# A change to a kernel

A Trainium2 kernel in raw Bass. Each change is traced through the code before it is run; then its result is given, and at the end why.

## The inputs

From the reference program:

~~~python
D_MODEL = 1024
BATCH = 1
SEQ = 512
DEPTH = 1
CHUNK = 64
Q_BLOCK = 128
SB_HEADS = 8
SB_HEAD_DIM = 64
SB_WIDTH = SB_HEADS * SB_HEAD_DIM
SSM_WIDTH = D_MODEL // 2
SSM_GROUP = 16
SSM_GROUPS = SSM_WIDTH // SSM_GROUP
SSM_STATE = 64
DT_MIN = 1e-3
DT_MAX = 1e-1
FFN_HIDDEN = ((8 * D_MODEL // 3 + 255) // 256) * 256
IN_SPLITS = (SB_WIDTH, 2 * SB_WIDTH, 3 * SB_WIDTH, 3 * SB_WIDTH + SSM_WIDTH,
             3 * SB_WIDTH + SSM_WIDTH + D_MODEL)
IN_COLS = 3 * SB_WIDTH + SSM_WIDTH + 2 * D_MODEL
N_MOD = 6
DEEPNORM_ALPHA = (2 * DEPTH) ** 0.25
DEEPNORM_BETA = (8 * DEPTH) ** -0.25
LN_EPS = 1e-5
_first_inputs = first_inputs
_narrow_inputs = first_inputs
DEPTH_2 = 2
GLA_HEADS = 4
GLA_DK = 64
GLA_DV = 128
GLA_GATE_RANK = 16
GLA_GATE_TAU = 16.0
GLA_CHUNK = 64
DSA_HEADS = 8
DSA_HD = 64
IDX_HEADS = 4
IDX_HD = 64
TOPK_MAX = 256
ROPE_THETA = 500000.0
ROPE_FRAC_DIV = 4
SGU_CHUNK = 128
SGU_GROUPS = 8
SGU_WIDTH = D_MODEL
D_FF = 2816
CONV_W = 3
EPS = 1e-6
def setup_inputs(seed=0):
    out = dict(first_inputs(seed))
    for name, value in second_inputs(seed + 1).items():
        if name != "x":
            out[name + "_2"] = value
    for name, value in third_inputs(seed + 2).items():
        if name != "x":
            out[name + "_3"] = value
    return out
def setup_inputs(seed=0):
    import zlib
    import numpy as np
    out = dict(_drawn_inputs(seed))
    spreads = {}
    factors = {'attn_norm_2': 2.774,
     'gla_head_g_2': 5.246,
     'sgu_norm_2': 14.853,
     'ffn_norm_2': 6.357,
     'ffn_conv_b_2': 5.734}
    for name, (base, spread) in spreads.items():
        noise = np.random.default_rng([zlib.crc32(name.encode()), seed]).standard_normal(out[name].shape)
        drawn = base * np.exp(spread * noise) if base else spread * noise
        out[name] = __import__('jax').numpy.asarray(drawn.astype(out[name].dtype))
    for name, factor in factors.items():
        out[name] = (out[name] * factor).astype(out[name].dtype)
    return out
~~~

## The kernel

This version passes the check below. Parts that the changes do not touch are left out, as marked.

~~~python
import math
from contextlib import ExitStack
import numpy as np
import concourse.bass as bass
from concourse import mybir
F32 = mybir.dt.float32
F32R = mybir.dt.float32r
I32 = mybir.dt.int32
ALU = mybir.AluOpType
ACT = mybir.ActivationFunctionType
AXX = mybir.AxisListType.X
P = 128
T = 512
# ... lines 14 to 43 left out
    parts, at = [], 0
# ... lines 45 to 83 left out
        self.handle, self.base, self.total = handle, 0, 0
    def up(self):
        self.total += 1
        return self.handle, 1
    def at(self, k):
        return self.handle, self.base + k
# ... lines 90 to 94 left out
def build_program(nc, a, out, debug=None, blocks=(1, 2, 3)):
    ctx = ExitStack()
    with ctx:
        def sbuf(name, shape, dt=F32):
            return ctx.enter_context(nc.sbuf_tensor(name, shape, dt))
        signals = {}
        def sig(name):
            if name not in signals:
                signals[name] = Signal(ctx.enter_context(nc.semaphore(name)))
            return signals[name]
        base_at = [nc.sbuf_base + (-nc.sbuf_base) % 64]
        def place(name, shape, dt=F32, at=None):
# ... lines 107 to 127 left out
        rows = place("rows", [P, 5, T])
        mod = place("mod", [P, 48])
        small = place("small", [P, 512])
        ps = ctx.enter_context(nc.psum_tensor("ps", [P, 8, 512], F32))
# ... lines 132 to 143 left out
        def parts(hi, lo, first=0):
# ... lines 145 to 248 left out
        def one_panel(sp, p, p_value, u):
# ... lines 250 to 252 left out
            for dst, src in info["g"].panels[info["j"]](u, info["slot"]):
                sp.dma_start(dst, src).then_inc(panel_in[info["slot"]].handle, 16)
# ... lines 255 to 293 left out
        def split_hi(act, g, u, j):
            for jj in range(g.ppu):
# ... lines 296 to 303 left out
                nc.scalar.activation(w_hi[:, s, :], weights[:, s, :], ACT.Copy).then_inc(hi_ready.handle, 1)
# ... lines 305 to 317 left out
        def mm_gemm(pe, name, x, ready=None, beside=None):
            g = plan[name]
            nt = len(g.tiles)
            for k in ("tile_act", "tile_dve"):
                if g.base[k]:
                    pe.wait_ge(sig(k).handle, g.base[k])
# ... lines 324 to 332 left out
            def emit(u, j):
# ... lines 334 to 349 left out
                for t, tile in enumerate(g.tiles):
                    bank = bank_of(g, j, t)
                    if j * nt + t >= BANKS or not isinstance(u, int):
# ... lines 353 to 356 left out
                        pe.wait_ge(sig(k).handle, (u + (bu - j)) * rate + (g.base[k] + idx + 1))
# ... lines 358 to 381 left out
        def take(eng, name, signal, tiles, fn, split, extra=None, begun=False, beside=None):
            g = plan[name]
            def emit(u, j):
# ... lines 385 to 388 left out
                for t in range(len(g.tiles)):
                    if t in tiles:
                        eng.wait_ge(marks.handle, u * g.marks + (g.base["marks"] + (t + 1) * g.ppu))
# ... lines 392 to 403 left out
        def phase(last=None):
# ... lines 405 to 408 left out
        def stepper(eng, name):
            s = sig(name)
            def step(ins):
                ins.then_inc(*s.up())
                eng.wait_ge(s.handle, s.total)
                return ins
# ... lines 415 to 417 left out
        def bl(c, n):
            return c.rearrange("p (a b) -> p a b", b=1).broadcast_to([c.shape[0], c.shape[1], n])
        def small_row(i):
            return rows[:, i, :]
        class Norm:
# ... lines 423 to 475 left out
            def vector_tiles(self, dve):
                Y = self.dst if self.dst is not None else self.CEN
                cur = self.CEN if self.center else self.src
                def lower(k):
                    dve.wait_ge(*sig("upper_ready").at(k + 1))
                    hi, lo = self.split[0][:, k, :].bitcast(F32), self.split[1][:, k, :]
# ... lines 482 to 509 left out
            def scalar_tiles(self, act):
# ... lines 511 to 521 left out
                def upper(k):
                    act.wait_ge(*sig("affine_ready").at(k + 1))
                    nc.scalar.activation(self.split[0][:, k, :], Y[:, k, :], ACT.Copy).then_inc(*sig("upper_ready").up())
# ... lines 525 to 546 left out
        class Stats:
# ... lines 548 to 552 left out
            def tensor(self, pe, m):
                if self.center and m == 1:
                    pe.wait_ge(sig("tile_dve").handle, self.g.base["tile_dve"] + 1)
                    nc.tensor.matmul(ps[:, 4, :], const("ones"), X[:, 0, :], start=True, stop=True)\
                      .then_inc(*sig("shift_summed").up())
            def vector(self, dve, m):
                for k in [m - 1] + [m] * (m == self.tiles - 1):
                    if k < 0 or not self.center:
                        continue
                    dve.wait_ge(sig("tile_dve").handle, self.g.base["tile_dve"] + k + 1)
# ... lines 563 to 576 left out
            def scalar(self, act, m):
                for k in [m - 1] + [m] * (m == self.tiles - 1):
# ... lines 579 to 582 left out
                    else:
                        act.wait_ge(sig("tile_dve").handle, self.g.base["tile_dve"] + k + 1)
# ... lines 585 to 597 left out
        def split_phase(jobs, before=None):
            jobs = [(s_[:, k, :], h[:, k, :], l[:, k, :]) for s_, h, l in jobs for k in range(s_.shape[1])]
            with phase() as block:
                @block.scalar
                def _(act):
                    if before:
                        before[1](act)
                    for s_, h, _ in jobs:
                        nc.scalar.activation(h, s_, ACT.Copy).then_inc(*sig("upper_ready").up())
                @block.vector
                def _(dve):
                    if before:
                        before[0](dve)
                    for k, (s_, h, l) in enumerate(jobs):
                        dve.wait_ge(*sig("upper_ready").at(k + 1))
                        nc.vector.tensor_tensor(l, s_, h.bitcast(F32), ALU.subtract)
        def start():
            xtok = big(2).rearrange("p k t -> p (k t)").rearrange("p (a n) -> p a n", a=TT)
            stage = big(3).rearrange("p k t -> p (k t)")[:, 0:VTILES * P].rearrange("p (a n) -> p a n", a=VTILES)
            with phase() as block:
                pieces = []
                for name, rows_ in VECTORS:
                    src = a[name]
                    flat = src.rearrange(" ".join("abcd"[:len(src.shape)]) + " -> (" + " ".join("abcd"[:len(src.shape)]) + ")")
                    v = flat.rearrange("(r p) -> r p", p=P)
                    at, left, r0 = COLUMN[name], rows_, 0
                    while left:
# ... lines 625 to 641 left out
                def _(act):
                    act.wait_ge(*sig("stage_zero").at(1))
                    for tile, p0, m, src in pieces:
                        act.dma_start(stage[p0:p0 + m, tile, :], src).then_inc(sig("vectors").handle, 16)
                    act.wait_ge(panel_in[0].handle, panel_list[0]["filled"])
                    nc.scalar.activation(w_hi[:, 0, :], weights[:, 0, :], ACT.Copy).then_inc(hi_ready.handle, 1)
                @block.tensor
                def _(pe):
                    pe.wait_ge(sig("loaded").handle, 32)
                    for k in range(KT):
                        for i in range(TT):
                            last = nc.tensor.transpose(ps[:, k % 4, i * P:(i + 1) * P], xtok[:, i, k * P:(k + 1) * P], ident)
                        last.then_inc(*sig("turned").up())
# ... lines 655 to 659 left out
                    last.then_inc(*sig("turned").up())
                @block.vector
                def _(dve):
                    for k in range(KT):
                        dve.wait_ge(*sig("turned").at(k + 1))
                        nc.vector.tensor_copy(X[:, k, :], ps[:, k % 4, :]).then_inc(*sig("turned_out").up())
                    dve.wait_ge(*sig("turned").at(KT + 1))
                    nc.vector.tensor_copy(cols[:, :], ps[:, 4:6, :].rearrange("p a n -> p (a n)")[:, 0:VTILES * P])
                    for i in range(2):
                        nc.vector.memset(small[:, i:i + 1], 0.0).then_inc(sig("hidden_done").handle, 1)
                    dve.wait_ge(hi_ready.handle, 1)
                    nc.vector.tensor_tensor(w_lo[:, 0, :], weights[:, 0, :], w_hi[:, 0, :].bitcast(F32), ALU.subtract)\
                      .then_inc(lo_ready.handle, 1)
        def finish():
            otok = big(2).rearrange("p k t -> p (k t)").rearrange("p (a n) -> p a n", a=TT)
            with phase() as block:
                @block.tensor
                def _(pe):
                    for n in range(8):
# ... lines 679 to 684 left out
                        last.then_inc(*sig("turned").up())
                @block.vector
                def _(dve):
                    for n in range(8):
                        dve.wait_ge(*sig("turned").at(n + 1))
# ... lines 690 to 742 left out
        def to(view, func=ACT.Identity, first=0, bias=None, scale=1.0):
            def fn(u, t, bank, nt=None):
                m = u * fn.nt + (first + t)
                b = bias(m) if bias else 0.0
                return nc.scalar.activation(at_tile(view, m), ps[:, bank, :], func, bias=b, scale=scale)
# ... lines 748 to 753 left out
        def tjob(name, x, view, func=ACT.Identity):
            def fn(u, t, bank):
                return nc.scalar.activation(view[:, t, bass.ds(u * 256, 256)] if not isinstance(u, int)
# ... lines 757 to 767 left out
        def ffn_phase(tag, kind, norm, taps=None, tap_bias=None, gain=None, alpha=1.0, center=True):
            g, go = plan[tag + "_in"], plan[tag + "_out"]
            b = g.base
# ... lines 771 to 777 left out
            def buf(j, t):
                return rows[:, 2 * (j % 2) + t, :]
            with phase() as block:
# ... lines 781 to 790 left out
                def _(act):
                    norm.scalar_stats(act, lambda: split_hi(act, g, 0, 0))
                    norm.scalar_tiles(act)
                    def emit(u, j):
# ... lines 795 to 802 left out
                        else:
                            nt = 2 if kind == "conv" else 1
                            for t in range(nt):
                                act.wait_ge(marks.handle, u * 2 + (b["marks"] + t + 1))
                                m = u + HT * t
                                nc.scalar.activation(buf(j, t), ps[:, bank_of(g, j, t), :], ACT.Identity,
                                                     scale=taps(2, m), bias=tap_bias(m)).then_inc(sig("tap_act").handle, 1)
# ... lines 810 to 813 left out
                        nc.scalar.activation(at_tile(hid_hi, u), res, ACT.Copy).then_inc(sig("hid_hi").handle, 1)
# ... lines 815 to 817 left out
                def _(dve):
# ... lines 819 to 825 left out
                    def emit(u, j):
# ... lines 827 to 855 left out
                        nc.vector.tensor_tensor(at_tile(hid_lo, u), res, at_tile(hid_hi, u).bitcast(F32), ALU.subtract)\
# ... lines 857 to 865 left out
        def merge_job(name, x, gate, total=None):
            nt = len(plan[name].tiles)
            def fn(u, t, bank):
                m = u * nt + t
                first = nc.vector.tensor_tensor(gate[:, m, :], gate[:, m, :], ps[:, bank, :], ALU.mult)
                if total is None:
                    return first
                first.then_inc(*sig("merge_step").up())
                nc.vector.wait_ge(sig("merge_step").handle, sig("merge_step").total)
                return nc.vector.tensor_tensor(total[:, m, :], total[:, m, :], gate[:, m, :], ALU.add)
# ... lines 876 to 879 left out
        class FirstNorm(Norm):
# ... lines 881 to 884 left out
            def scalar_stats(self, act, beside=None):
                nc.scalar.activation(small[:, 0:8], cols[:, COLUMN["c"]:COLUMN["c"] + KT], ACT.Silu)\
# ... lines 887 to 900 left out
        ADA = [big_words(8, 0, 2048), rows[:, 0:4, :].rearrange("p k t -> p (k t)")]
        def ada_add(acc, w, k):
            c = small[:, k:k + 1]
# ... lines 904 to 911 left out
        def mod_bias(step, lo, hi):
            c = slice(lo * KT, hi * KT)
            b = COLUMN["b_ada"]
            step(nc.vector.tensor_tensor(mod[:, c], ps[:, 7, c], cols[:, b + lo * KT:b + hi * KT], ALU.add))
            for part in (1, 2, 4, 5):
                if lo <= part < hi:
# ... lines 918 to 946 left out
        def mod_col(part):
            def at(k):
                i = part * KT + k
                return mod[:, i:i + 1] if isinstance(i, int) else mod[:, bass.ds(i, 1)]
            return at
        def stick_breaking(QK, V, out_view):
            scale = 64 ** -0.5
# ... lines 954 to 959 left out
            with phase() as block:
# ... lines 961 to 1003 left out
                def _(act):
                    step = stepper(act, "act_step")
                    def soft(h):
# ... lines 1007 to 1011 left out
                        step(nc.scalar.activation(ex, ex, ACT.Exp, scale=-1.0))
                        nc.scalar.activation(ex, ex, ACT.Ln, bias=1.0).then_inc(*sig("soft_ready").up())
                    soft(0)
                    for h in range(8):
# ... lines 1016 to 1018 left out
                        nc.scalar.activation(EX[h % 3], LB[h % 2], ACT.Exp).then_inc(*sig("weight_ready").up())
                @block.vector
                def _(dve):
                    step = stepper(dve, "dve_step")
                    def scaled(h):
# ... lines 1024 to 1026 left out
                        nc.vector.tensor_scalar(OM[h % 3], Z[:, 0:CAUSAL], scale, None, ALU.mult)\
# ... lines 1028 to 1031 left out
                            last = nc.vector.tensor_tensor(d, d, const("before"), ALU.mult)
# ... lines 1033 to 1043 left out
                    for h in range(8):
                        lb, om = LB[h % 2], OM[h % 3]
                        dve.wait_ge(*sig("soft_ready").at(h + 1))
                        step(nc.vector.scalar_tensor_tensor(lb, om, 0.0, EX[h % 3], ALU.min, ALU.subtract))
                        step(nc.vector.tensor_tensor(om, lb, om, ALU.subtract))
# ... lines 1049 to 1060 left out
        def block1():
            c1 = lambda n: (lambda k: col(n, k))
# ... lines 1063 to 1081 left out
            products([merge_job("sb_up", ACTS, big(6)),
                      fjob("glu", parts(act_hi, act_lo, 4), GL, ACT.Sigmoid, bias=c1("b_glu"))])
# ... lines 1084 to 1093 left out
            normalize(X, KT, True, LN_EPS, c1("ln1_g"), c1("ln1_b"), dst=X, stats=True)
            ffn_phase("ffn1", "swiglu", Norm(X, KT, True, LN_EPS, mod_col(4), mod_col(3), split=(act_hi, act_lo)),
                      gain=mod_col(5))
            normalize(X, KT, True, LN_EPS, c1("ln2_g"), c1("ln2_b"), dst=X, stats=True)
        def s5(U, YS):
            L, NCH, NP = 8, T // 8, 16
            def words(i, at, n):
                return big_words(i, at, n)
# ... lines 1102 to 1108 stand in the diff
            rowsf = rows[:, 0:4, :].rearrange("p a n -> p (a n)")
            Cpad = rowsf[:, 0:1024].rearrange("p (r m g s) -> p r m g s", r=2, m=4, g=2)
            tA = rowsf[:, 1024:1536].rearrange("p (j c) -> p j c", j=NP)
            tB = rowsf[:, 1536:2048].rearrange("p (j c) -> p j c", j=NP)
            R = words(1, 0, 8192).rearrange("p (r j d c) -> p r j d c", r=2, j=NP, d=L)
            BB = words(3, 4608, 1024).rearrange("p (r j c) -> p r j c", r=2, j=NP)
# ... lines 1115 to 1123 stand in the diff
            ar, ai = cols[:, ab[0]:ab[0] + 16], cols[:, ab[1]:ab[1] + 16]
            PI2 = 2 * math.pi
            C1 = 6.28125
            C2 = float(np.float32(PI2 - C1) - np.float32(PI2 - C1) % np.float32(2.0 ** -21))
            C3 = float(np.float32(PI2 - C1 - C2))
            MAGIC = 1.5 * 2.0 ** 23
            UV = U.rearrange("p m (n l) -> p m n l", l=L)
            with phase() as block:
# ... lines 1132 to 1140 left out
                def _(dve):
# ... lines 1142 to 1147 left out
                    TS, TTT, STT = nc.vector.tensor_scalar, nc.vector.tensor_tensor, nc.vector.scalar_tensor_tensor
                    TTT(lr, ar, dt, ALU.mult)
                    step(TTT(li, ai, dt, ALU.mult))
                    step(TS(kq, li, 1.0 / PI2, MAGIC, ALU.mult, ALU.add))
                    step(TS(kq, kq, MAGIC, None, ALU.subtract))
                    for c in (C1, C2, C3):
                        step(STT(red if c != C1 else red, kq, -c, li if c == C1 else red, ALU.mult, ALU.add))
# ... lines 1155 to 1162 stand in the diff
                    step(TTT(den, t0, t1, ALU.add))
                    step(nc.vector.reciprocal(den, den))
                    step(TS(xr, Lr, 1.0, None, ALU.subtract))
                    step(TTT(t0, xr, ar, ALU.mult))
                    step(TTT(t1, Li, ai, ALU.mult))
                    step(TTT(t0, t0, t1, ALU.add))
                    step(TTT(fr, t0, den, ALU.mult))
                    step(TTT(t0, Li, ar, ALU.mult))
                    step(TTT(t1, xr, ai, ALU.mult))
                    step(TTT(t0, t0, t1, ALU.subtract))
                    step(TTT(fi, t0, den, ALU.mult))
                    for r in range(2):
                        for g in range(2):
                            step(TS(Cpad[:, r, :, g, :], Cnat[:, r], const(f"group{g}", 1), None, ALU.mult))
                    nc.vector.tensor_copy(s2, fr).then_inc(*sig("c_padded").up())
                    step(nc.vector.memset(R[:, :, :, 0, :], 0.0))
                    for g in range(2):
# ... lines 1180 to 1182 left out
                        FR, FI = bl(fr[q], 16), bl(fi[q], 16)
                        step(TTT(tA[q, :, 0:16], br, FR, ALU.mult))
                        step(TTT(tB[q, :, 0:16], bi, FI, ALU.mult))
                        step(TTT(R[q, 0, :, 0, c], tA[q, :, 0:16], tB[q, :, 0:16], ALU.subtract))
                        step(TTT(tA[q, :, 0:16], br, FI, ALU.mult))
                        step(TTT(tB[q, :, 0:16], bi, FR, ALU.mult))
                        step(TTT(R[q, 1, :, 0, c], tA[q, :, 0:16], tB[q, :, 0:16], ALU.add))
                    LR, LI = bl(Lr, 32), bl(Li, 32)
                    for d in range(1, L):
                        pr, pi = R[:, 0, :, d - 1, :], R[:, 1, :, d - 1, :]
                        step(TTT(tA, pr, LR, ALU.mult))
                        step(TTT(tB, pi, LI, ALU.mult))
                        step(TTT(R[:, 0, :, d, :], tA, tB, ALU.subtract))
                        step(TTT(tA, pr, LI, ALU.mult))
# ... lines 1197 to 1239 stand in the diff
                            dve.wait_ge(*sig("inside_done").at(m - 1))
                        for q in range(4):
                            w = slice(32 * q, 32 * q + 32)
                            last = nc.vector.tensor_copy(KB[w, m % 2, :, w],
                                                         ps[w, m % 2, 0:256].rearrange("p (d c) -> p d c", d=L))
                        last.then_inc(*sig("kernel_out").up())
                @block.scalar
                def _(act):
                    act.wait_ge(*sig("dt_turned").at(1))
# ... lines 1249 to 1254 stand in the diff
                        for q in range(4):
                            last = nc.scalar.activation(
                                US[32 * (d % 4):32 * (d % 4) + 32, d // 4].rearrange("p (m r) n -> p r m n", r=4)[:, q],
                                UV[32 * q:32 * q + 32, :, :, L - 1 - d], ACT.Copy)
                    last.then_inc(*sig("steps_stacked").up())
                    for n in range(16):
                        r, h, j = n // 8, n // 4 % 2, 4 * (n % 4)
                        act.wait_ge(*sig("power_turned").at(n + 1))
# ... lines 1263 to 1268 stand in the diff
                      .then_inc(*sig("g_first").up())
                    for m in range(4):
                        act.wait_ge(*sig("y_ready").at(m + 1))
                        nc.scalar.activation(YS[:, m, :], ps[:, 4 + m, :], ACT.Copy)
                @block.gpsimd
                def _(pool):
                    step = stepper(pool, "pool_step")
                    pool.wait_ge(*sig("g_first").at(1))
# ... lines 1277 to 1290 stand in the diff
                def _(pe):
                    pe.wait_ge(*sig("dt_rows").at(1))
                    nc.tensor.transpose(ps[:, 0, 0:16], ldtw, ident[0:16, 0:16]).then_inc(*sig("dt_turned").up())
                    pe.wait_ge(*sig("powers_ready").at(1))
                    for n in range(16):
                        r, h, j = n // 8, n // 4 % 2, 4 * (n % 4)
                        if n >= 4:
# ... lines 1298 to 1304 left out
                    for r in range(2):
                        for j in range(NP):
                            for h in range(2):
                                last = nc.tensor.matmul(ps[:, 4 + 2 * r + j // 8, 64 * (j % 8):64 * (j % 8) + 64],
                                                        RT[:, r, h, j, :], US[:, h, j, :], start=h == 0, stop=h == 1)
                    last.then_inc(*sig("chunks_in").up())
                    pe.wait_ge(*sig("chunks_in").at(1))
                    for r in range(2):
                        for m in range(4):
                            last = nc.tensor.transpose(ps[:, r, m * P:(m + 1) * P],
# ... lines 1315 to 1321 stand in the diff
                        for q in range(4):
                            o = ps[32 * q:32 * q + 32, m % 2, 0:256]
                            nc.tensor.matmul(o, BB[:, 0, 4 * m + q, :], Gr[:, 0:L, 4 * m + q, :], start=True, stop=False)
                            last = nc.tensor.matmul(o, BB[:, 1, 4 * m + q, :], Gn[:, 0:L, 4 * m + q, :], start=False, stop=True)
                        last.then_inc(*sig("kernel_ready").up())
                    kernels(0)
                    for m in range(4):
                        if m < 3:
                            kernels(m + 1)
                        y = ps[:, 4 + m, :].rearrange("p (n l) -> p n l", l=L)
                        pe.wait_ge(*sig("kernel_out").at(m + 1))
                        pe.wait_ge(*sig("scanned").at(1))
                        for d in range(L):
                            last = nc.tensor.matmul(y[:, :, d:L], KB[:, m % 2, d, :], UV[:, m, :, 0:L - d],
                                                    start=d == 0, stop=False, skip_group_check=True)
                        last.then_inc(*sig("inside_done").up())
                        for q in range(4):
# ... lines 1339 to 1345 stand in the diff
            NC = T // 64
            B, DM, DL = part_of(1, 0, 2), part_of(1, 2, 4), part_of(1, 4, 6)
            E1, E2, E3, E4 = (part_of(2, 2 * i, 2 * i + 2) for i in range(4))
            QD, KD, KE, QE = (part_of(6, 2 * i, 2 * i + 2) for i in range(4))
            KTOK = flat(part_of(7, 4, 6)).rearrange("p (m i c) -> p m i c", m=2, i=TT)
            ATT = part_of(1, 4, 8)
# ... lines 1352 to 1359 left out
            with phase() as block:
# ... lines 1361 to 1410 left out
                def _(act):
# ... lines 1412 to 1417 left out
                    step(nc.scalar.activation(DL, DL, ACT.Exp, scale=-1.0))
                    nc.scalar.activation(DL, DL, ACT.Ln, bias=1.0).then_inc(*sig("soft_ready").up())
                    act.wait_ge(*sig("decays_ready").at(1))
                    nc.scalar.activation(E1, DM, ACT.Exp)
                    nc.scalar.activation(E2, DM, ACT.Exp, scale=-1.0)
                    nc.scalar.activation(E3, DL, ACT.Exp, scale=-1.0)
                    nc.scalar.activation(E4, B, ACT.Exp).then_inc(*sig("exps_ready").up())
                    act.wait_ge(*sig("k_turned").at(1))
                    nc.scalar.activation(KTOK.rearrange("p m i c -> p (m i c)"),
                                         ps[:, 2:4, :].rearrange("p b n -> p (b n)"), ACT.Copy).then_inc(*sig("k_tok").up())
# ... lines 1428 to 1432 left out
                def _(dve):
# ... lines 1434 to 1436 left out
                    step(nc.vector.tensor_tensor(DM, DM, DL, ALU.subtract))
# ... lines 1438 to 1441 left out
                    step(nc.vector.tensor_tensor(ch(DM), ch(B), point(B, 32), ALU.subtract))
                    nc.vector.tensor_tensor(ch(DL), ch(B), point(B, 63), ALU.subtract).then_inc(*sig("decays_ready").up())
# ... lines 1444 to 1469 left out
        def rotate(XS):
            TMP = big(1)
            COS, SIN = flat(part_of(2, 0, 1)), flat(part_of(2, 1, 2))
            with phase() as block:
                @block.sync
                def _(sp):
                    for dst, name in ((COS, "cos"), (SIN, "sin")):
                        sp.dma_start(dst, a["constants"][:, CONST_AT[name]:CONST_AT[name] + T])\
                          .then_inc(sig("tables_in").handle, 16)
                @block.tensor
                def _(pe):
                    for t in range(8):
                        last = nc.tensor.matmul(ps[:, t, :], const("turn"), XS[t // 4][:, t % 4, :], start=True, stop=True)
                    last.then_inc(*sig("turned").up())
                @block.vector
                def _(dve):
                    step = stepper(dve, "dve_step")
                    dve.wait_ge(*sig("turned").at(1))
# ... lines 1488 to 1494 left out
        def select_keys(IQ, IK, NB, MASK):
# ... lines 1496 to 1502 left out
            top = small[:, 0:24]
            cnt = small[:, 24:27]
            iw = small[:, 32:48].rearrange("p (i h) -> p i h", i=TT)
            with phase() as block:
# ... lines 1507 to 1517 left out
                def _(act):
                    for n in range(4 * NB3):
# ... lines 1520 to 1523 left out
                        nc.scalar.activation(RL[n % 2][:, 0:NS[b]], ps[:, n % 8, 0:NS[b]], ACT.Relu, scale=0.125)\
                          .then_inc(*sig("index_relu").up())
                @block.vector
                def _(dve):
# ... lines 1528 to 1547 left out
                    base = h.total
                    with dve.Fori(0, K // 8 - 1) as i:
                        for b in range(NB3):
                            nc.vector.max(top[:, 8 * b:8 * b + 8], WK[b][:, 0:NS[b]]).then_inc(h.handle, 1)
                        dve.wait_ge(h.handle, i * (2 * NB3) + (base + NB3))
# ... lines 1553 to 1556 left out
                        dve.wait_ge(h.handle, i * (2 * NB3) + (base + 2 * NB3))
                    h.total += 2 * NB3 * (K // 8 - 1)
                    for b in range(NB3):
# ... lines 1560 to 1567 left out
                        step(nc.vector.tensor_scalar(cnt[:, b:b + 1], cnt[:, b:b + 1], -1.0, float(K), ALU.mult, ALU.add))
# ... lines 1569 to 1571 left out
                        step(nc.vector.tensor_scalar(m, gt, 1.0, -NEG, ALU.subtract, ALU.mult))
        def sparse_attention(BQ, BK, NB, MASK, OUT):
# ... lines 1574 to 1580 left out
            mx = [small[:, 64 + 4 * i:68 + 4 * i] for i in range(2)]
            nm = [small[:, 72 + 4 * i:76 + 4 * i] for i in range(2)]
            sm = [small[:, 80 + 4 * i:84 + 4 * i] for i in range(2)]
            with phase() as block:
# ... lines 1585 to 1623 left out
                def _(act):
                    def turn_out(h):
# ... lines 1626 to 1628 left out
                        nc.scalar.activation(PT[h % 2], TP[:, 0:CAUSAL], ACT.Copy).then_inc(*sig("probs_out").up())
                    def head_out(h):
                        r = 64 * (h % 2)
                        act.wait_ge(*sig("values_ready").at(h + 1))
                        nc.scalar.activation(OUT[r:r + 64, h // 2, :], ps[r:r + 64, 6 + h % 2, :], ACT.Copy)\
                          .then_inc(*sig("head_out").up())
                    for h in range(8):
# ... lines 1636 to 1638 left out
                        for i in range(TT):
                            w = slice(MOFF[i], MOFF[i] + P * (i + 1))
                            last = nc.scalar.activation(EX[h % 2][:, w], SM[h % 2][:, w], ACT.Exp, scale=0.125,
# ... lines 1642 to 1661 left out
                def _(dve):
                    def masked(h):
# ... lines 1664 to 1666 left out
                        for i in range(TT):
                            n = P * (i + 1)
                            w = slice(MOFF[i], MOFF[i] + n)
                            last = nc.vector.tensor_tensor_reduce(
                                out=SM[h % 2][:, w], in0=S[:, SOFF[i]:SOFF[i] + n], in1=MASK[:, w], scale=1.0,
# ... lines 1672 to 1681 left out
        def sgu(U, V):
# ... lines 1683 to 1685 left out
            st = small[:, 0:48].rearrange("p (i h s) -> p i h s", i=TT, h=2)
            mv = small[:, 48:56].rearrange("p (i s) -> p i s", i=TT)
            sd = small[:, 56:60]
            TMP = [f5[:, 2048:2560], f5[:, 2560:3072]]
            with phase() as block:
                @block.sync
                def _(sp):
                    for dst, name in ((GB, "sgu_ln_g_2"), (BB, "sgu_ln_b_2")):
                        sp.dma_start(dst, a[name].broadcast_to([P, 1024])).then_inc(sig("sgu_rows").handle, 16)
# ... lines 1695 to 1716 left out
                def _(dve):
# ... lines 1718 to 1731 left out
                    for i in range(TT):
                        last = nc.vector.tensor_scalar(V[:, i, :], V[:, i, :], mv[:, i, 0:1], sd[:, i:i + 1],
                                                       ALU.subtract, ALU.mult)
# ... lines 1735 to 1751 left out
        def block2():
# ... lines 1753 to 1758 left out
            def narrow(u, t, bank):
                if t == 0:
                    return nc.scalar.activation(ALR, ps[0:16, bank, :], ACT.Copy)
                return nc.scalar.activation(NB[:, t - 1, :], ps[:, bank, 0:68], ACT.Copy)
# ... lines 1763 to 1784 left out
            return Norm(X, KT, False, RMS_EPS, column("final_norm_2", 0), dst=X, split=(act_hi, act_lo), stats=True)
        def hgrn(Q, Fz, V, K):
            lb, om = small[:, 0:8], small[:, 8:16]
            e0, e1, mm = small[:, 16:24], small[:, 24:32], small[:, 32:40]
# ... lines 1789 to 1791 left out
            with phase() as block:
# ... lines 1793 to 1797 left out
                def _(dve):
                    step = stepper(dve, "dve_step")
                    step(nc.vector.tensor_tensor(mm, l0, l1, ALU.max))
                    step(nc.vector.tensor_tensor(e0, l0, mm, ALU.subtract))
                    nc.vector.tensor_tensor(e1, l1, mm, ALU.subtract).then_inc(*sig("logits_ready").up())
# ... lines 1803 to 1818 left out
                def _(act):
                    act.wait_ge(*sig("logits_ready").at(1))
                    nc.scalar.activation(small[:, 16:32], small[:, 16:32], ACT.Exp).then_inc(*sig("logit_exps").up())
                    for k in range(KT):
                        nc.scalar.activation(K[:, k, :], Fz[:, k, :], ACT.Sigmoid, scale=-1.0).then_inc(*sig("act_step").up())
                        act.wait_ge(sig("act_step").handle, sig("act_step").total)
# ... lines 1825 to 1830 left out
        def hgrn_heads(Q, K, B, V, h0):
# ... lines 1832 to 1846 left out
            with phase() as block:
                @block.scalar
                def _(act):
# ... lines 1850 to 1854 left out
                    for lv in range(2):
                        act.wait_ge(*sig("level_diff").at(lv + 1))
                        nc.scalar.activation(LEVEL[lv], LEVEL[lv], ACT.Exp).then_inc(*sig("level_exp").up())
                    for m in range(4):
                        act.wait_ge(*sig("k_turned").at(m + 1))
                        nc.scalar.activation(KTOK[:, m, :], ps[:, m, :], ACT.Copy).then_inc(*sig("k_tok").up())
                    for lv in range(2, LEVELS):
                        act.wait_ge(*sig("level_diff").at(lv + 1))
                        nc.scalar.activation(LEVEL[lv % 3], LEVEL[lv % 3], ACT.Exp).then_inc(*sig("level_exp").up())
# ... lines 1864 to 2053 left out
~~~

## The check

Each version is built for the chip and then run in the instruction-level simulator with its race detector on. The run must end, and the outputs must be finite and agree with the reference within bounds. A version can fail by a data race, a semaphore race, a deadlock, NaN or inf, wrong values, a read of memory that it has not written, or a refusal by the build. The simulator fills memory that was never written with NaN and refuses most reads of bytes that still belong to an earlier tile.

## Change 1, to the kernel above

~~~diff
--- before.py
+++ after.py
@@ -1102,7 +1102,7 @@
             def v16(i):
                 return small[:, 16 + 16 * i:32 + 16 * i]
             (dt, lr, li, kq, red, mag, sn, sh, Lr, Li, den, xr, fr, fi, t0, t1, s2) = (v16(i) for i in range(17))
-            L8, L8i, T1, T2 = (small[:, 320 + 32 * i:352 + 32 * i] for i in range(4))
+            cs, wr, wi, decay8, l2r, l2i, l4r, l4i = (v16(i) for i in range(17, 25))
             nat = words(3, 0, 1024)
             Bnat = nat[:, 0:512].rearrange("p (r j c) -> p r j c", r=2, j=NP)
             Cnat = nat[:, 512:1024].rearrange("p (r m s) -> p r m s", r=2, m=4)
@@ -1115,9 +1115,16 @@
             RT = words(3, 0, 8192).rearrange("p (r h j s) -> p r h j s", r=2, h=2, j=NP)
             US = words(5, 0, 2048).rearrange("p (h j n) -> p h j n", h=2, j=NP)
             KB = words(5, 0, 2048).rearrange("p (b d c) -> p b d c", b=2, d=L)
-            HS = words(1, 1024, 65 * 32).rearrange("p (n r j) -> p n r j", r=2, j=NP)
-            Gn = words(1, 3104, 4608).rearrange("p (d j c) -> p d j c", d=9, j=NP)
+            HS = words(1, 0, 2048).rearrange("p (r j n) -> p r j n", r=2, j=NP)
+            Gn = words(1, 2048, 4608).rearrange("p (d j c) -> p d j c", d=9, j=NP)
             Gr = words(3, 0, 4608).rearrange("p (d j c) -> p d j c", d=9, j=NP)
+            DECAY = words(1, 6656, 1024).rearrange("p (j n) -> p j n", j=NP)
+            poolA, poolB = (w.rearrange("p (j c) -> p j c", j=NP) for w in (words(3, 5632, 512), words(1, 7680, 512)))
+            TEMP = [words(3, 6144 + 1024 * i, 1024).rearrange("p (j n) -> p j n", j=NP) for i in range(2)]
+            lateA, lateB = (words(3, 6144 + 512 * i, 512).rearrange("p (j c) -> p j c", j=NP) for i in range(2))
+            TURN32 = rowsf[:, 1024:2048].rearrange("p (r j n) -> p r j n", r=2, j=NP)
+            TURN = words(5, 0, 2048).rearrange("p (r j n) -> p r j n", r=2, j=NP)
+            m0, m1 = (rows[:, 4, 256 * i:256 * i + 256] for i in range(2))
             ldt = rowsf[0:16, 0:2]
             ldtw = rowsf[0:16, 128:256]
             ab = (COLUMN["ssm_a_re"], COLUMN["ssm_a_im"])
@@ -1155,8 +1162,8 @@
                     TS(red, red, 3.1415925, -3.1415925, ALU.min, ALU.max).then_inc(*sig("angle_ready").up())
                     dve.wait_ge(*sig("polar_ready").at(1))
                     step(TTT(t0, sh, sh, ALU.mult))
-                    step(TS(t0, t0, -2.0, 1.0, ALU.mult, ALU.add))
-                    step(TTT(Lr, mag, t0, ALU.mult))
+                    step(TS(cs, t0, -2.0, 1.0, ALU.mult, ALU.add))
+                    step(TTT(Lr, mag, cs, ALU.mult))
                     step(TTT(Li, mag, sn, ALU.mult))
                     step(TTT(t0, ar, ar, ALU.mult))
                     step(TTT(t1, ai, ai, ALU.mult))
@@ -1197,43 +1204,78 @@
                         step(TTT(tB, pi, LR, ALU.mult))
                         step(TTT(R[:, 1, :, d, :], tA, tB, ALU.add))
                     nc.vector.tensor_copy(s2, fr).then_inc(*sig("powers_ready").up())
-                    cr, ci = Lr, Li
-                    er, ei = xr, mag
-                    for _ in range(3):
-                        step(TTT(t0, cr, cr, ALU.mult))
-                        step(TTT(t1, ci, ci, ALU.mult))
-                        step(TTT(s2, cr, ci, ALU.mult))
-                        step(TTT(er, t0, t1, ALU.subtract))
-                        step(TS(ei, s2, 2.0, None, ALU.mult))
-                        cr, ci = er, ei
-                    step(nc.vector.tensor_copy(L8[:, 0:16], cr))
-                    step(nc.vector.tensor_copy(L8[:, 16:32], cr))
-                    step(TS(L8i[:, 0:16], ci, -1.0, None, ALU.mult))
-                    step(nc.vector.tensor_copy(L8i[:, 16:32], ci))
+                    def square(dr, di, sr, si):
+                        step(TTT(t0, sr, sr, ALU.mult))
+                        step(TTT(t1, si, si, ALU.mult))
+                        step(TTT(s2, sr, si, ALU.mult))
+                        step(TTT(dr, t0, t1, ALU.subtract))
+                        step(TS(di, s2, 2.0, None, ALU.mult))
+                    def turned(dst, src, a, b):
+                        n = src.shape[-1]
+                        WR, WI = bl(wr, n), bl(wi, n)
+                        step(TTT(a, src[:, 0], WR, ALU.mult))
+                        step(TTT(b, src[:, 1], WI, ALU.mult))
+                        step(TTT(dst[:, 0], a, b, ALU.subtract))
+                        step(TTT(a, src[:, 0], WI, ALU.mult))
+                        step(TTT(b, src[:, 1], WR, ALU.mult))
+                        step(TTT(dst[:, 1], a, b, ALU.add))
+                    square(l2r, l2i, Lr, Li)
+                    square(l4r, l4i, l2r, l2i)
+                    square(wr, wi, cs, sn)
+                    for _ in range(2):
+                        square(wr, wi, wr, wi)
+                    step(nc.vector.memset(TURN32[:, 0, :, 0:1], 1.0))
+                    step(nc.vector.memset(TURN32[:, 1, :, 0:1], 0.0))
+                    n = 1
+                    while n < 32:
+                        turned(TURN32[:, :, :, n:2 * n], TURN32[:, :, :, 0:n],
+                               *(m[:, 0:16 * n].rearrange("p (j n) -> p j n", j=NP) for m in (m0, m1)))
+                        square(wr, wi, wr, wi)
+                        n *= 2
                     dve.wait_ge(*sig("chunks_in").at(1))
                     nc.vector.tensor_copy(BB, R[:, :, :, 0, :]).then_inc(*sig("input_kept").up())
                     dve.wait_ge(*sig("input_kept").at(1))
-                    step(nc.vector.memset(HS[:, 0], 0.0))
+                    step(nc.vector.tensor_copy(DECAY, bl(decay8, 64)))
+                    step(nc.vector.memset(DECAY[:, :, 0:1], 0.0))
+                    step(nc.vector.memset(HS[:, :, :, 0:1], 0.0))
+                    turned(TURN[:, :, :, 32:64], TURN32, TEMP[0][:, :, 0:32], TEMP[1][:, :, 0:32])
+                    dve.wait_ge(*sig("table_copied").at(1))
+                    ur, ui = (ps[:, 4 + 2 * r:6 + 2 * r, :].rearrange("p b (j n) -> p (b j) n", n=64)[:, :, 0:63]
+                              for r in range(2))
+                    c1, s1 = TURN[:, 0, :, 1:64], TURN[:, 1, :, 1:64]
+                    hr, hi = HS[:, 0, :, 1:64], HS[:, 1, :, 1:64]
+                    a, b = TEMP[0][:, :, 1:64], TEMP[1][:, :, 1:64]
+                    TTT(a, s1, ui, ALU.mult)
+                    TTT(b, s1, ur, ALU.mult)
+                    TTT(hr, c1, ur, ALU.mult)
+                    step(TTT(hi, c1, ui, ALU.mult))
+                    TTT(hr, hr, a, ALU.add)
+                    step(TTT(hi, hi, b, ALU.subtract))
                     for r in range(2):
-                        step(nc.vector.tensor_copy(HS[:, 1:65, r, :].rearrange("p n j -> p j n"),
-                                                   ps[:, 4 + 2 * r:6 + 2 * r, :].rearrange("p b (j n) -> p (b j) n", n=64)))
-                    nc.vector.memset(KB, 0.0).then_inc(*sig("states_in").up())
-                    base = sig("scan_step").total
-                    with dve.Fori(0, NCH - 2) as i:
-                        def state(k, lo, hi):
-                            return HS.rearrange("p n r j -> p n (r j)")[:, bass.ds(i + k, 1), lo:hi]\
-                                .rearrange("p a c -> p (a c)")
-                        h = sig("scan_step").handle
-                        nc.vector.tensor_tensor(T1, state(1, 0, 32), L8, ALU.mult).then_inc(h, 1)
-                        nc.vector.tensor_tensor(T2[:, 0:16], state(1, 16, 32), L8i[:, 0:16], ALU.mult).then_inc(h, 1)
-                        nc.vector.tensor_tensor(T2[:, 16:32], state(1, 0, 16), L8i[:, 16:32], ALU.mult).then_inc(h, 1)
-                        dve.wait_ge(h, i * 5 + (base + 3))
-                        nc.vector.tensor_tensor(T2, T1, T2, ALU.add).then_inc(h, 1)
-                        dve.wait_ge(h, i * 5 + (base + 4))
-                        nc.vector.tensor_tensor(state(2, 0, 32), state(2, 0, 32), T2, ALU.add).then_inc(h, 1)
-                        dve.wait_ge(h, i * 5 + (base + 5))
-                    sig("scan_step").total += 5 * (NCH - 2)
-                    nc.vector.tensor_copy(s2, fr).then_inc(*sig("scanned").up())
+                        flat_state = HS[:, r].rearrange("p j n -> p (j n)")
+                        last = nc.vector.tensor_tensor_scan(TEMP[r].rearrange("p j n -> p (j n)"),
+                                                            DECAY.rearrange("p j n -> p (j n)"), flat_state, 0.0,
+                                                            ALU.mult, ALU.add)
+                    step(last)
+                    gr, gi = TEMP
+                    step(TTT(DECAY, TURN[:, 1], gi, ALU.mult))
+                    step(TTT(HS[:, 0], TURN[:, 0], gr, ALU.mult))
+                    step(TTT(HS[:, 0], HS[:, 0], DECAY, ALU.subtract))
+                    step(TTT(DECAY, TURN[:, 1], gr, ALU.mult))
+                    step(TTT(HS[:, 1], TURN[:, 0], gi, ALU.mult))
+                    step(TTT(HS[:, 1], HS[:, 1], DECAY, ALU.add))
+                    nc.vector.memset(KB, 0.0).then_inc(*sig("scanned").up())
+                    dve.wait_ge(*sig("g_first").at(1))
+                    for d in range(4, L + 1):
+                        base, (pr, pi) = (0, (l4r, l4i)) if d == 4 else (d - 1, (Lr, Li))
+                        PR, PI = bl(pr, 32), bl(pi, 32)
+                        step(TTT(lateA, Gr[:, base], PR, ALU.mult))
+                        step(TTT(lateB, Gn[:, base], PI, ALU.mult))
+                        step(TTT(Gr[:, d], lateA, lateB, ALU.add))
+                        step(TTT(lateA, Gn[:, base], PR, ALU.mult))
+                        step(TTT(lateB, Gr[:, base], PI, ALU.mult))
+                        step(TTT(Gn[:, d], lateA, lateB, ALU.subtract))
+                    nc.vector.tensor_copy(s2, fr).then_inc(*sig("g_late").up())
                     for m in range(4):
                         dve.wait_ge(*sig("kernel_ready").at(m + 1))
                         if m >= 2:
@@ -1249,6 +1291,7 @@
                     nc.scalar.activation(dt, ps[:, 0, 0:16], ACT.Exp).then_inc(*sig("dt_ready").up())
                     act.wait_ge(*sig("angle_ready").at(1))
                     nc.scalar.activation(mag, lr, ACT.Exp)
+                    nc.scalar.activation(decay8, lr, ACT.Exp, scale=float(L))
                     nc.scalar.activation(sn, red, ACT.Sin)
                     nc.scalar.activation(sh, red, ACT.Sin, scale=0.5).then_inc(*sig("polar_ready").up())
                     for d in range(L):
@@ -1263,6 +1306,7 @@
                         nc.scalar.activation(RT[:, r, h, j:j + 4, :].rearrange("p j s -> p (j s)"), ps[:, n % 4, :],
                                              ACT.Copy).then_inc(*sig("power_out").up())
                     act.wait_ge(*sig("input_kept").at(1))
+                    nc.scalar.activation(TURN[:, :, :, 0:32], TURN32, ACT.Copy).then_inc(*sig("table_copied").up())
                     act.wait_ge(*sig("c_turned").at(1))
                     nc.scalar.activation(Gr[:, 0].rearrange("p j c -> p (j c)"), ps[:, 0, :], ACT.Copy)
                     nc.scalar.activation(Gn[:, 0].rearrange("p j c -> p (j c)"), ps[:, 1, :], ACT.Copy, scale=-1.0)\
@@ -1277,14 +1321,14 @@
                     pool.wait_ge(*sig("powers_ready").at(1))
                     LR, LI = bl(Lr, 32), bl(Li, 32)
                     TTT = nc.gpsimd.tensor_tensor
-                    for d in range(1, L + 1):
-                        step(TTT(tA, Gr[:, d - 1], LR, ALU.mult))
-                        step(TTT(tB, Gn[:, d - 1], LI, ALU.mult))
-                        step(TTT(Gr[:, d], tA, tB, ALU.add))
-                        step(TTT(tA, Gn[:, d - 1], LR, ALU.mult))
-                        step(TTT(tB, Gr[:, d - 1], LI, ALU.mult))
-                        last = TTT(Gn[:, d], tA, tB, ALU.subtract)
-                        if d < L:
+                    for d in range(1, 4):
+                        step(TTT(poolA, Gr[:, d - 1], LR, ALU.mult))
+                        step(TTT(poolB, Gn[:, d - 1], LI, ALU.mult))
+                        step(TTT(Gr[:, d], poolA, poolB, ALU.add))
+                        step(TTT(poolA, Gn[:, d - 1], LR, ALU.mult))
+                        step(TTT(poolB, Gr[:, d - 1], LI, ALU.mult))
+                        last = TTT(Gn[:, d], poolA, poolB, ALU.subtract)
+                        if d < 3:
                             step(last)
                     last.then_inc(*sig("g_ready").up())
                 @block.tensor
@@ -1315,7 +1359,7 @@
                                                        Cpad[:, r, m].rearrange("p g s -> p (g s)"), ident)
                     last.then_inc(*sig("c_turned").up())
                     pe.wait_ge(*sig("g_ready").at(1))
-                    pe.wait_ge(*sig("states_in").at(1))
+                    pe.wait_ge(*sig("g_late").at(1))
                     def kernels(m):
                         if m >= 2:
                             pe.wait_ge(*sig("kernel_out").at(m - 1))
@@ -1339,7 +1383,7 @@
                             for t in range(L):
                                 for G, r in ((Gr, 0), (Gn, 1)):
                                     last = nc.tensor.matmul(y[32 * q:32 * q + 32, :, t], G[:, t + 1, 4 * m + q, :],
-                                                            HS[:, 0:NCH, r, 4 * m + q], start=False, stop=True,
+                                                            HS[:, r, 4 * m + q, :], start=False, stop=True,
                                                             skip_group_check=True)
                         last.then_inc(*sig("y_ready").up())
         def gla(AQ, AK, V, ALR, W2, AR, OUT):
~~~

### Trace

1. Hunks in order.
- Names: `L8, L8i, T1, T2` (small 320:448) become `cs … l4i`, v16(17..24), small 288:416.
- Views: `HS` becomes (r j n) at words(1,0,2048); `Gn` moves to 2048:6656. New are `DECAY`, `poolA/B`, `TEMP`, `lateA/B`, `TURN32`, `TURN`, and `m0/m1` in rows row 4.
- `cs` keeps the cosine.
- DVE: squarings, a rotation table, rotated inputs from banks 4-7, two scans, rotation back, G[4..8]. `states_in` and the Fori scan go; `g_late` comes.
- ACT: `decay8` and the copy of `TURN32` (`table_copied`).
- Pool: d = 1..3 only.
- PE: waits `g_late`; reads `HS[:, r, 4*m+q, :]`.

2. Layout. In buffer 1: HS 0:2048, Gn 2048:6656 (9·16·32 = 4608), DECAY 6656:7680, poolB 7680:8192. In buffer 3: Gr 0:4608, BB 4608:5632, poolA 5632:6144, TEMP 6144:7168 and 7168:8192; lateA/B 6144:7168 reuse TEMP[0]. All stay inside the old spans of R and RT. TURN shares words(5,0,2048) with US and KB. TURN32 is 2·16·32 = 1024 words over tA and tB. v16(24) ends at 416 of 512. Unprinted lines decide whether row 4 or small 288:320 holds something else; no printed line in s5 uses them.

3. Is the old content dead at each overwrite? RT and US are read by PE up to `chunks_in`, which DVE awaits before writing BB. R's last reader is the BB copy, and `dve.wait_ge(*sig("input_kept").at(1))` precedes DECAY, HS and TEMP. ACT writes TURN and Gn only after its own `input_kept` wait. Pool writes poolA/B after `g_first`, which ACT raises after that same wait. tA and tB were DVE scratch, every use stepped, and Pool no longer touches them. This closes.

4. Table, by hand. `cs = 1 - 2·sh²`, `sn` = sin, so w1 = e^{iθ}. `square(wr, wi, cs, sn)` gives power 2; two more give 8. Does `square(wr, wi, wr, wi)` clobber its source? t0, t1 and s2 are formed and awaited before dr and di are written, so it does not. Entry 0 is 1 + 0i. n=1 writes entry 1 with w; n=2 writes 2:4 with w²; n=16 writes 16:32 with w¹⁶, scratch 16·16 = 256 words, exactly m0. After the loop wr holds w³². Then `turned(TURN[..32:64], TURN32, …)` writes w³²..w⁶³. The first-trip shapes are [P,16,1] on all operands. The values agree.

5. ACT fills TURN[..0:32] while DVE fills 32:64. Do they meet? With j stride 64 the halves are disjoint. ACT's source TURN32 was finished with steps before `input_kept`. DVE then waits `table_copied` before reading `c1, s1`. No race.

6. Rotated inputs. Old state: HS[0]=0, HS[1]=u[0], HS[k] = L⁸·HS[k-1]+u[k-1]; only entries 0..63 were used. The new one takes u[0:63] into entries 1..63. Multiplying by conj(wⁿ): real c·ur + s·ui, imaginary c·ui − s·ur. The code has a = s·ui, b = s·ur, `hr + a`, `hi − b`. Each instruction has one PSUM operand and one SBUF operand, as the Trainium skill's PSUM page requires. The view [P,16,64] over two banks is uniform (512 = 8·64), sliced to 63.
The three unstepped writes a, b, hr are followed by a stepped write and its wait. The Trainium skill's PSUM page makes the VectorE queue strict FIFO, so that awaited later completion covers them, and there is at least one intervening op for the data read. `TTT(hr, hr, a)` is likewise covered by the stepped hi before the scans.

7. Scan. Flat order is (j n), 16·64 = 1024. `DECAY[:, :, 0:1]` = 0 and HS entry 0 = 0 reset at every j; otherwise g[n] = e^{8·lr}·g[n-1] + x[n]. `decay8` is exp(lr·8) from ACT before the `sh` that raises `polar_ready`. TEMP is fully written by the scans; only the second is awaited, after the first in FIFO. Rotation back: HS0 = C·gr − S·gi, HS1 = C·gi + S·gr. DECAY is reused only after its stepped reads. Correct.

8. Accuracy. A rotor magnitude error enters as roughly |w|^{2m}; rounding near 1e-7 in w1 over as many as 1008 powers gives up to about 1e-4 in the far chunks, usually less. The bound is not printed. This is the one numeric doubt; it shows no plain fault.

9. KB memset over TURN. The last TURN reads are stepped, so `memset(KB, 0.0)` is safe, and it raises `scanned`. PE reads HS only after `pe.wait_ge(*sig("scanned").at(1))`. DVE's reads of banks 4-7 also end before `scanned`, ahead of the y matmuls. The copies into KB come after the many stepped late-G operations. HS[:, r, j, :] has 64 columns, matching y[:, :, t].

10. G powers. Pool makes 1,2,3 from 0,1,2. DVE at d=4 uses base 0 with L⁴, then 5..8 from 4..7 with L. Gn holds minus the imaginary part: Gr·Lr + Gn·Li and Gn·Lr − Gr·Li are right. Both engines only read entry 0 and Lr, Li; their outputs and scratch are separate. lateA/B overwrite TEMP[0] after its last stepped read. PE waits both `g_ready` and `g_late` before any kernel matmul. BB is ready by then too.

11. Removed `states_in`: its only printed waiter is replaced. Cycle check: PE `chunks_in` → DVE `input_kept` → ACT `table_copied` and `g_first` (with PE `c_turned`, needing only `chunks_in` in the printed waits) → DVE `g_late` → PE `kernel_ready` → DVE `kernel_out`. No cycle. Banks 0 and 1: ACT's reads finish by `g_first`, ahead of `kernels(0)` via `g_late`.

12. Legality. Pool's operands are all SBUF; the DVE inputs all start at partition 0, so no quadrant mismatch. The flattened scan operands are contiguous fp32. Python scope: `a, b = TEMP…` makes `a` local in the DVE body, which would matter only if left-out lines of that body, such as 1142-1147, read the input dict; no printed DVE line there does. The star-unpacked generators are consumed at once with the current n.

13. Ranking. No certain fault is found. The riskiest new access is TURN over US, then KB over TURN; the `input_kept` waits, the `table_copied` wait and the stepped last TURN read close it. The remaining doubts are rotor precision and unseen uses of row 4 and small 288:320. The forecast is a pass.

Verdict before the run: it passes the check (chance of passing: 82 in 100).

### Result

The version passed the check.

## Why change 1 passed

A near version failed with a data race:

~~~text
RaceCondition: Single-core race (core 0)
READ(rows_61) without proper synchronization with prior op WRITE(rows_61) which is DVE instruction #304, but this READ is only synchronized with DVE instructions through #278.
Prior Instruction I-2231 : DVE Memset wait:S[dve_step]>=124 out=[dt.float32@rows_61_set+1024:[[2560, 128], [32, 16]]] mode=Const constant=1065353216  update:S[dve_step]++1
Current Instruction I-2549 : ACT Activation wait:S[chunks_in]>=1 out=[dt.float32@arena_49_set+20480:[[34816, 128], [64, 32], [1, 32]]] in=[dt.float32@rows_61_set+1024:[[2560, 128], [1, 1024]], 0, 1, 0] func=ActivationFunctionType.Copy  update:S[table_copied]++1
~~~

From that version to this one:

~~~diff
--- before.py
+++ after.py
@@ -1306,7 +1306,6 @@
                         nc.scalar.activation(RT[:, r, h, j:j + 4, :].rearrange("p j s -> p (j s)"), ps[:, n % 4, :],
                                              ACT.Copy).then_inc(*sig("power_out").up())
-                    act.wait_ge(*sig("chunks_in").at(1))
+                    act.wait_ge(*sig("input_kept").at(1))
                     nc.scalar.activation(TURN[:, :, :, 0:32], TURN32, ACT.Copy).then_inc(*sig("table_copied").up())
-                    act.wait_ge(*sig("input_kept").at(1))
                     act.wait_ge(*sig("c_turned").at(1))
                     nc.scalar.activation(Gr[:, 0].rearrange("p j c -> p (j c)"), ps[:, 0, :], ACT.Copy)
~~~

The easiest place to break is ACT's copy of the rotation table. DVE builds `TURN32` in `rows` with stepped instructions, and ACT reads all 1024 words of it in `nc.scalar.activation(TURN[:, :, :, 0:32], TURN32, ACT.Copy)`. DVE's own `dve_step` waits do not order ACT. What does is `act.wait_ge(*sig("input_kept").at(1))` above the copy. DVE raises `input_kept` from the BB copy, which it issues after the last stepped table write.

In the near version only `chunks_in` stood above that copy. PE raises `chunks_in`, and PE had waited for DVE only as far as the power work (likely `powers_ready`). That frees `US` for overwriting but says nothing about the table. The message shows this: the Activation waits `S[chunks_in]>=1`, DVE is known through #278, and the unordered write is #304, a Memset of 1065353216 (1.0) with step 32 and count 16, which is `TURN32[:, 0, :, 0:1]`. The rule comes from the message: of the work of engines other than the producer, a wait orders only what its increment's producer had already been ordered after. `input_kept` also carries `chunks_in`, since DVE waits for that before the BB copy, so the `US` overwrite by ACT stays ordered.

On a chip. No chip run of this version is shown, and a pass in the simulator leaves that open.

The trace in hindsight. The forecast was right. Step 5 decided it: it places the stepped `TURN32` writes before `input_kept`, the signal that ACT in the near version did not wait for above the copy. Step 3 closes the `US`, `R` and `RT` overwrites with that wait and, for BB over `RT`, with DVE's own `chunks_in` wait. Recounted: scratch 16·16 = 256 words; 2·8·63 = 1008 powers; v16(24) ends at 416. The pass settles, for the simulator and this check, step 8's precision doubt, step 2's unseen users of row 4 and small 288:320, and step 12's question about `a` in the left-out lines; each of these rested on lines or bounds not printed. Step 13 ranks `TURN` over `US` first, whereas the near run broke on the read of `TURN32`, which step 5 had closed.

To carry over. When one engine copies a table that another engine builds, check that the semaphore it waits on is raised after the last table write, and not merely after the destination's old readers. A signal from a third engine carries, of the work of the engine that builds the table, only what that third engine itself had waited for.
